# A change to a kernel

A Trainium2 kernel in raw Bass. Each change is traced through the code before it is run; then its result is given, and at the end why.

## The inputs

From the reference program:

~~~python
D_MODEL = 1024
BATCH = 1
SEQ = 512
DEPTH = 2
HEAD_DIM = 64
D_MIX = D_MODEL
DN_HEADS = 6
DN_WIDTH = DN_HEADS * HEAD_DIM
FX_HEADS = 6
FX_WIDTH = FX_HEADS * HEAD_DIM
POOL_GROUPS = 4
POOL_WIDTH = D_MIX - DN_WIDTH - FX_WIDTH
POOL_GROUP_DIM = POOL_WIDTH // POOL_GROUPS
POOL_WINDOWS = (2, 4, 8, 16)
CONV_WIDTH = 4
DN_CHUNK = 64
FX_BLOCK = 128
D_FF = 2816
N_EXPERTS = 8
TOP_K = 2
D_FF_EXPERT = 1536
N_DENSE = (DEPTH + 1) // 2
N_MOE = DEPTH // 2
EPS = 1e-6
N_IN = 4 * DN_WIDTH + 2 * DN_HEADS + 3 * FX_WIDTH + FX_HEADS + POOL_WIDTH
F32 = jnp.float32
DEPTH_2 = 1
CHUNK = 64
N_MEM = 256
A_HEADS = 8
A_HEAD_DIM = 64
A_WIDTH = A_HEADS * A_HEAD_DIM
DECAY_LORA = 64
AAA_LORA = 64
GATE_LORA = 128
LNX_EPS = 64e-5
B_BLOCKS = 8
B_WIDTH = 512
B_BLOCK_DIM = B_WIDTH // B_BLOCKS
B_CONV = 4
LRU_C = 8.0
X_HEADS = 4
X_HEAD_DIM = D_MODEL // X_HEADS
FFN_CONV = 3
NORM_EPS = 1e-6
RWKV_COLS = 3 * A_WIDTH + DECAY_LORA + AAA_LORA + GATE_LORA
_drawn_inputs = setup_inputs
def setup_inputs(seed=0):
    out = dict(first_inputs(seed))
    for name, value in second_inputs(seed + 1).items():
        if name != "x":
            out[name + "_2"] = value
    return out
def setup_inputs(seed=0):
    import zlib
    import numpy as np
    out = dict(_drawn_inputs(seed))
    spreads = {}
    factors = {'fx_qnorm': 3.849,
     'fx_knorm': 3.444,
     'b_in_2': 2.725,
     'k_k_2': 8.0,
     'k_a_2': 3.254,
     'lnx_g_2': 4.09,
     'lnx_b_2': 8.0,
     'conv_b_b_2': 3.892,
     'b_rg_a_2': 8.0,
     'b_rg_x_2': 8.0,
     'norm_x_g_2': 8.0,
     'norm_mem_g_2': 7.849,
     'ffn_conv_b_2': 33.618,
     'norm_ffn_g_2': 8.0}
    for name, (base, spread) in spreads.items():
        noise = np.random.default_rng([zlib.crc32(name.encode()), seed]).standard_normal(out[name].shape)
        drawn = base * np.exp(spread * noise) if base else spread * noise
        out[name] = __import__('jax').numpy.asarray(drawn.astype(out[name].dtype))
    for name, factor in factors.items():
        out[name] = (out[name] * factor).astype(out[name].dtype)
    return out
~~~

## The kernel

This version passes the check below. Parts that the changes do not touch are left out, as marked.

~~~python
import math
from contextlib import ExitStack
import concourse.bass as bass
from concourse import mybir
F32 = mybir.dt.float32
F32R = mybir.dt.float32r
ALU = mybir.AluOpType
ACT = mybir.ActivationFunctionType
AX = mybir.AxisListType
P = 128
T = 512
D = 1024
DT = D // P
TT = T // P
# ... lines 15 to 32 left out
        self.m, self.nc, self.what, self.sems, self.tensors = m, m.nc, m.name(what), [], 0
    def sb(self, name, shape, dt=F32):
        self.tensors += 1
        return self.enter_context(self.nc.sbuf_tensor(f"{self.what}_{self.tensors}_{name}", shape, dt))
    def banks(self, n=8):
        return self.enter_context(self.nc.psum_tensor(f"{self.what}_psum", [P, n, BANK], F32))
    def sem(self, name):
        s = self.m.free_sems.pop() if self.m.free_sems else self.nc.alloc_semaphore(f"{name}_{self.what}_{len(self.sems)}")
        self.sems.append(s)
        return s
# ... lines 43 to 85 left out
def setup_phase(m, persist):
# ... lines 87 to 90 left out
    m.ident = persist.sb("ident", [P, P])
# ... lines 92 to 101 left out
    with Phase(m, "setup") as ph:
        stage = ph.sb("stage", [P, stages, P])
        xs = ph.sb("xs", [P, TT, D])
        ps = ph.banks()
        zeroed, filled, const, masked = ph.sem("zeroed"), ph.sem("filled"), ph.sem("const"), ph.sem("masked")
        x_landed, turned, copied = ph.sem("x_landed"), ph.sem("turned"), ph.sem("copied")
        block = ph.enter_context(nc.Block())
# ... lines 109 to 134 left out
        def _(sp):
            sp.dma_start(xs[:, :, :], m.ins["x"][0].rearrange("(t p) d -> p t d", p=P)).then_inc(x_landed, 16)
            sp.wait_ge(zeroed, 1)
            for s, r, k, o, width, src in places:
                sp.dma_start(stage[r:r + k, s, o:o + width], src).then_inc(filled, 16)
# ... lines 140 to 156 left out
        def _(dve):
            for n, (kind, k) in enumerate(jobs):
                dve.wait_ge(turned, n + 1)
                dst, w = (m.xT[:, k, :], T) if kind == "x" else (m.params[:, k * P:(k + 1) * P], P)
                dve.tensor_copy(dst, ps[:, n % 8, 0:w]).then_inc(copied, 1)
# ... lines 162 to 165 left out
    def __init__(self, m, ph, ps, x, gain, hi, lo, nt=DT, n=T, full=None):
# ... lines 167 to 170 left out
        self.squared, self.summed, self.root, self.done, self.rounded = (
            ph.sem(s) for s in ("squared", "summed", "root", "normed", "norm_rounded"))
# ... lines 173 to 200 left out
    def __init__(self, m, ph, ps, x, gain, hi, lo, n=T, full=None, rstd=None, keep=None):
# ... lines 202 to 250 left out
        self.rounded, self.done = ph.sem("y_rounded"), ph.sem("y_done")
# ... lines 252 to 279 left out
        block = ph.enter_context(nc.Block())
        @block.scalar
        def _(act):
            norm.roots(act)
            norm.round_tiles(act)
        @block.tensor
        def _(pe):
            norm.sum_up(pe)
        @block.vector
        def _(dve):
            norm.scale(dve)
            norm.rest_tiles(dve)
# ... lines 292 to 300 left out
        self.after, self.tiles_a_group = after, tiles_a_group
        self.taken, self.base = None, None
# ... lines 303 to 320 left out
def dense_phase(m, make_jobs, what="dense", first=None):
    nc = m.nc
    with Phase(m, what) as ph:
# ... lines 324 to 326 left out
        ps = ph.banks()
        landed = [[ph.sem(f"landed{s}{q}") for q in range(2)] for s in range(2)]
        first = first and first(ph, ps[:, 7:8])
        rounded, split, full, taken = (ph.sem(s) for s in ("rounded", "split", "full", "taken"))
        jobs = make_jobs(ph, ps, first)
        block = ph.enter_context(nc.Block())
# ... lines 333 to 343 left out
        def place(j, i, k):
# ... lines 345 to 367 left out
            def _(pool):
                first.add_up(pool)
# ... lines 370 to 461 left out
def swiglu_jobs(m, ph, ps, buffers, norm, gate, up, down, ft, first):
    hid_hi, hid_lo, s, h = buffers
    scaled, silu_done, h_done, h_rounded = (ph.sem(n) for n in ("scaled", "silu_done", "h_done", "h_rounded"))
# ... lines 465 to 504 left out
    m.before = persist.sb("before", [P, CH])
# ... lines 506 to 510 left out
def make_masks(m, pool, done):
    n = 0
    def step(ins):
        nonlocal n
        n += 1
        ins.then_inc(done, 1)
        pool.wait_ge(done, n)
    def keep(view, base, pattern, mult, op=ALU.is_ge, fill=0.0):
        step(pool.affine_select(out=view, in_=view, compare_op=op, fill=fill, base=base, pattern=pattern,
                                channel_multiplier=mult))
    halves = (slice(0, CH), slice(CH, P))
    for mask, base in ((m.upto, 0), (m.before, -1)):
# ... lines 523 to 548 left out
def chunk_phase(m, r):
# ... lines 550 to 552 left out
    with Phase(m, "chunk") as ph:
# ... lines 554 to 556 left out
        ps = ph.banks()
# ... lines 558 to 564 left out
        block = ph.enter_context(nc.Block())
# ... lines 566 to 571 left out
        def place(s, out, bank, t):
# ... lines 573 to 750 left out
        ps = ph.banks()
        u_full, u_new, s_full, s_dec, s_new = (ph.sem(s) for s in ("u_full", "u_new", "s_full", "s_dec", "s_new"))
        held = ph.sb("held", [P, pairs, HD])
        block = ph.enter_context(nc.Block())
# ... lines 755 to 810 left out
        ps = ph.banks()
        begun, full, kept = ph.sem("begun"), ph.sem("full"), ph.sem("kept")
        block = ph.enter_context(nc.Block())
# ... lines 814 to 838 left out
        def _(dve):
            for p in range(pairs):
                dve.wait_ge(full, p + 1)
                y = r.y_t[:, p, :].rearrange("p (t h n) -> p h t n", t=TT, h=2)
                new = ps[:, 2 * p:2 * p + 2, 0:TT * CH].rearrange("p h (t n) -> p h t n", t=TT)
                if r.decayed:
                    dve.tensor_copy(y, new).then_inc(kept, 1)
                else:
                    dve.tensor_tensor(y, y, new, ALU.add).then_inc(kept, 1)
def turn_part(m, ph, ps, pairs, n=T, banks=8):
    nt = n // P
    tiles = [(src, dst, tile) for src, dst, k in pairs for tile in range(k)]
    turned, kept = ph.sem("turned"), ph.sem("kept")
    def tensor(pe):
        for k, (src, _, tile) in enumerate(tiles):
# ... lines 854 to 859 left out
        for k, (_, dst, tile) in enumerate(tiles):
# ... lines 861 to 867 left out
        block = ph.enter_context(m.nc.Block())
        @block.tensor
        def _(pe):
            turn.tensor(pe)
        @block.vector
        def _(dve):
            turn.vector(dve)
# ... lines 875 to 884 left out
def add_job(m, w, ps, nf=2):
# ... lines 886 to 896 left out
def woven_phase(m, what, make_groups, first, make_aside):
    nc = m.nc
    with Phase(m, what) as ph:
# ... lines 900 to 902 left out
        ps = ph.banks()
        landed = [ph.sem(f"landed{s}") for s in range(3)]
        norm = first(ph, ps[:, 7:8])
        rounded, split, full, taken = (ph.sem(s) for s in ("rounded", "split", "full", "taken"))
        groups = make_groups(ph, ps, norm)
        aside = make_aside(ph, ps, taken)
        block = ph.enter_context(nc.Block())
        halves = [(g, k) for g in range(len(groups)) for k in range(2)]
        N = len(halves)
        bank = lambda g: 4 * (g % 2)
        landed_by, total = [], [0, 0, 0]
        for h, (g, _) in enumerate(halves):
# ... lines 915 to 929 left out
        def _(pool):
            norm.add_up(pool)
            aside.gpsimd(pool)
# ... lines 933 to 991 left out
def dn_aside(m, ph, ps, taken, l, mix, s, r, fx):
# ... lines 993 to 1006 left out
        ph.sem(n) for n in ("tap", "conv", "silu", "squared", "summed", "logged", "rooted", "normed"))
    (fsquared, fsummed, flogged, frooted, fnormed) = (
        ph.sem(n) for n in ("fsquared", "fsummed", "flogged", "frooted", "fnormed"))
    g_act, g_dve, rows_done, spread, made, turned, kept = (
        ph.sem(n) for n in ("g_act", "g_dve", "rows_done", "spread", "made", "turned", "kept"))
# ... lines 1012 to 1176 left out
    def step(dve, ins):
        steps[0] += 1
        ins.then_inc(pooled, 1)
        dve.wait_ge(pooled, steps[0])
# ... lines 1181 to 1335 left out
def forget_attention_part(m, ph, ps, r, fx, masked):
    H, PIECES = 6, 6 * TT
    q, k, v, v_tok, o_t, q_even, k_even = fx.q, fx.k, fx.v, fx.v_tok, fx.o, fx.q_even, fx.k_even
    prob, prob_t = (m.nc.alloc_sbuf_tensor_at(m.name(n), [P, DT, T], F32, offset=at) for n, at in (("prob", m.hi_at), ("prob_t", m.lo_at)))
    top, total = ph.sb("top", [P, 2, TT]), ph.sb("total", [P, 2, TT])
    v_turned, v_kept, even_copied, even_own, odd_own, odd_keys = (
        ph.sem(s) for s in ("v_turned", "v_kept", "even_copied", "even_own", "odd_own", "odd_keys"))
    scored, causal, topped, exped, inverse, normed, turned, kept, out_full, out_kept = (
        ph.sem(s) for s in ("scored", "causal", "topped", "exped", "inverse", "normed", "turned", "kept", "out_full", "out_kept"))
# ... lines 1345 to 1474 left out
def dn_core_phase(m, layer, r, fx):
    nc = m.nc
    pairs, L = 3, 6
    with Phase(m, "core") as ph:
# ... lines 1479 to 1482 left out
        ps = ph.banks()
# ... lines 1484 to 1492 left out
        weighed, squared, summed, rooted, normed = (ph.sem(s) for s in ("weighed", "squared", "summed", "rooted", "normed"))
        attention = forget_attention_part(m, ph, ps, r, fx, masked)
        block = ph.enter_context(nc.Block())
# ... lines 1496 to 1685 left out
        def _(act):
            for k in range(2):
                act.activation(own(1, k), r.rhs_rows[0:HD, :], ACT.Copy, scale=r.row_of_head[0:HD, 2 + k:3 + k]).then_inc(own_1, 1)
# ... lines 1689 to 1692 left out
            for p in range(pairs):
                act.wait_ge(swapped, p + 1)
                act.wait_ge(masked, p + 1)
                act.activation(nt[:, p], one(4 + p % 2), ACT.Copy).then_inc(nt_swapped, 1)
            attention.scalar(act, -1)
            for n, (l, p) in enumerate(order):
# ... lines 1699 to 1701 left out
                act.activation(p1[:, p], one(n % 2), ACT.Copy).then_inc(p1_kept, 1)
                attention.scalar(act, n)
            for p in range(pairs):
                act.wait_ge(w_full, p + 1)
                act.activation(r.w_t[:, p, :].rearrange("p (t h n) -> p h t n", t=TT, h=2), two(0), ACT.Copy).then_inc(w_kept, 1)
# ... lines 1707 to 1719 left out
        def _(dve):
# ... lines 1721 to 1788 left out
            for p in range(pairs):
                dve.wait_ge(y_kept, p + 1)
                dve.scalar_tensor_tensor(out=r.z_t[:, p, :], in0=r.y_t[:, p, :], scalar=col(m, f"dn_onorm_{layer}"), in1=r.z_t[:, p, :],
                                         op0=ALU.mult, op1=ALU.mult).then_inc(weighed, 1)
            dve.wait_ge(rooted, 2)
            dve.wait_ge(weighed, pairs)
# ... lines 1795 to 1817 left out
            r.last = s.sb("last", [P, 3, NCH])
# ... lines 1819 to 1847 left out
def router_phase(m, prob, chosen, h, x_tok):
    nc = m.nc
    E = EXPERTS
    with Phase(m, "router") as ph:
# ... lines 1852 to 1856 left out
        ps = ph.banks()
        landed, lower_done, parts, full, centred, exped, v_done, turned, kept = (
            ph.sem(s) for s in ("landed", "lower_done", "parts", "full", "centred", "exped", "v_done", "turned", "kept"))
        block = ph.enter_context(nc.Block())
        @block.sync
        def _(sp):
            sp.dma_start(w[:, :, :], k_major(m.ins["router"][0])).then_inc(landed, 16)
        @block.gpsimd
        def _(pool):
            pool.memset(lower[:, :, :, :], 1.0).then_inc(lower_done, 1)
            pool.wait_ge(lower_done, 1)
            pool.affine_select(out=lower[:, :, :, :], in_=lower[:, :, :, :], compare_op=ALU.is_ge, fill=0.0, base=-1,
                               pattern=[[0, TT], [1, E], [-1, E]], channel_multiplier=0).then_inc(lower_done, 1)
        @block.scalar
        def _(act):
            act.wait_ge(landed, 16)
            act.activation(w_hi[:, :, :], w[:, :, :], ACT.Copy).then_inc(parts, 1)
            def keep(tiles):
                for k in tiles:
                    act.wait_ge(turned, k + 1)
                    act.activation(x_tok[:, :, k * P:(k + 1) * P], ps[:, 4 + k % 4, :].rearrange("p (t n) -> p t n", t=TT),
                                   ACT.Copy).then_inc(kept, 1)
            keep(range(0, 4))
            act.wait_ge(centred, 1)
            act.activation(prob[:, :, :], prob[:, :, :], ACT.Exp).then_inc(exped, 1)
            keep(range(4, DT))
        @block.tensor
        def _(pe):
            def turn(tiles):
                for k in tiles:
                    if k >= 4:
                        pe.wait_ge(kept, k - 3)
                    for t in range(TT):
                        last = pe.transpose(ps[:, 4 + k % 4, t * P:(t + 1) * P], h[:, k, t * P:(t + 1) * P], m.ident[:, :])
                    last.then_inc(turned, 1)
# ... lines 1892 to 1903 left out
        def _(dve):
            n = 0
            def step(ins):
                nonlocal n
                n += 1
                ins.then_inc(v_done, 1)
                dve.wait_ge(v_done, n)
# ... lines 1911 to 1915 left out
            dve.tensor_tensor(prob[:, :, :], logits[:, :, :], top[:, :].unsqueeze(2).to_broadcast([P, TT, E]),
                              ALU.subtract).then_inc(centred, 1)
            for t in range(TT):
# ... lines 1919 to 1921 left out
                step(dve.tensor_tensor(ties[:, t], other, own, ALU.is_equal))
# ... lines 1923 to 1925 left out
            step(dve.tensor_reduce(chosen[:, :, :], above[:, :, :, :], AX.X, ALU.add))
            step(dve.tensor_scalar(chosen[:, :, :], chosen[:, :, :], 2.0, None, ALU.is_lt))
            dve.wait_ge(exped, 1)
            step(dve.tensor_tensor(prob[:, :, :], prob[:, :, :], chosen[:, :, :], ALU.mult))
            step(dve.tensor_reduce(top[:, :], prob[:, :, :], AX.X, ALU.add))
            step(dve.reciprocal(top[:, :], top[:, :]))
# ... lines 1932 to 1957 stand in the diff
                for t in range(TT):
                    last = pe.transpose(ps[0:E, b, t * P:(t + 1) * P], src[:, t, :], m.ident[:, :])
                last.then_inc(turned, 1)
            pe.wait_ge(v_done, ENDS)
            pe.matmul(ps[0:E, 2, 0:1], m.upto[0:E, 0:E], tiles[0:E, :], start=True, stop=True).then_inc(ended, 1)
            pe.wait_ge(v_done, ENDS + 7)
# ... lines 1964 to 1969 left out
            last.then_inc(made, 1)
            pe.matmul(ps[0:1, 5, 0:N], expert[0:E, :], mine[0:E, :], start=True, stop=True)
            pe.matmul(ps[0:1, 6, 0:1], m.ones[0:E, 0:1], tiles[0:E, :], start=True, stop=True).then_inc(made, 1)
        @block.vector
        def _(dve):
            n = 0
            def step(ins):
                nonlocal n
# ... lines 1978 to 1984 stand in the diff
            step(dve.memset(one[0:E, :], 1.0))
            dve.wait_ge(turned, 2)
            step(dve.tensor_copy(chosen_t[0:E, :], ps[0:E, 0, :]))
            step(dve.tensor_copy(prob_t[0:E, :], ps[0:E, 1, :]))
# ... lines 1989 to 1994 left out
            assert n == ENDS
            dve.wait_ge(ended, 1)
# ... lines 1997 to 1999 left out
            step(dve.tensor_scalar(before[0:E, :], item[0:E, :], begin[0:E, :], None, ALU.is_ge))
            step(dve.tensor_tensor(mine[0:E, :], mine[0:E, :], before[0:E, :], ALU.mult))
            step(dve.tensor_scalar(shift[0:E, :], item[0:E, :], begin[0:E, :], -float(P), ALU.subtract, ALU.mult))
# ... lines 2003 to 2013 stand in the diff
    U = A + B
    SLOT_A, SLOT_B = DT * BANK, 6 * BANK
    halves = lambda v: SLOT_A // 2 if v % U < A else SLOT_B // 2
# ... lines 2017 to 2021 left out
    assert ITEMS < ITEM_COLS
    with Phase(m, "experts") as ph:
        raw = [ph.sb(f"raw{s}", [P, SLOT_A]) for s in range(2)]
# ... lines 2025 to 2041 stand in the diff
            return eng.value_load(table[0:1, ITEM_COLS:ITEM_COLS + 1], min_val=1, max_val=ITEMS)
        @block.sync
        def _(sp):
            def load(i, v, e):
                slot = v % 2
                c = v % U
                for q in range(2):
                    sp.wait_ge(split, i * (2 * U) + (2 * v + (2 if c < 2 else q + 1)))
                    if c < A:
                        dst = raw[slot][:, :].rearrange("p (o k n) -> p o k n", o=1, k=DT)
                        rows = slice(q * (DT // 2), (q + 1) * (DT // 2))
                        sp.dma_start(dst[:, :, rows, :], (gate, up)[c % 2][:, bass.ds(e, 1), rows, c // 2 * BANK:(c // 2 + 1) * BANK]
                                     ).then_inc(landed[slot][q], 16)
                    else:
                        half, part = down_units[c - A]
                        dst = raw[slot][:, 0:SLOT_B].rearrange("p (o k n) -> p o k n", o=1, k=6)
                        rows = slice(3 * q, 3 * q + 3)
                        sp.dma_start(dst[:, :, rows, :],
                                     down[:, bass.ds(e, 1), part, rows, half * BANK:(half + 1) * BANK]).then_inc(landed[slot][q], 16)
            load(0, 0, sp.value_load(table[0:1, 0:1], min_val=0, max_val=EXPERTS - 1))
            with sp.Fori(0, items(sp)) as i:
                expert = lambda: sp.value_load(table[0:1, bass.ds(i, 1)], min_val=0, max_val=EXPERTS - 1)
                e = expert()
                for v in range(1, A):
                    load(i, v, e)
                e = expert()
                for v in range(A, U):
                    load(i, v, e)
# ... lines 2070 to 2075 stand in the diff
                n = halves(v)
                act.wait_ge(landed[v % 2][q], landed_by(i, v))
                if q == 0:
                    act.wait_ge(used, i * U + (v + 1))
                s = slice(q * n, (q + 1) * n)
# ... lines 2081 to 2087 stand in the diff
            round_gathered(0)
            with act.Fori(0, items(act)) as i:
                def round_result(half):
                    act.wait_ge(used, i * U + (U - 2 + half + 3))
                    act.activation(y_hi[:, half, :], ps[:, 6 + half, :], ACT.Copy, scale=slot_weight[:, 0:1]).then_inc(y_rounded, 1)
                for v in range(U):
                    round_half(i, v + 1, 0)
                    if v == U - 1:
                        round_result(1)
                    round_half(i, v + 1, 1)
                    if v < A and v % 2 == 0:
# ... lines 2099 to 2115 stand in the diff
            def rest_half(i, v, q):
                n = halves(v)
                s = slice(q * n, (q + 1) * n)
                dve.wait_ge(rounded, i * (2 * U) + (2 * v + q + 1))
                dve.tensor_tensor(w_lo[v % 2][:, s], raw[v % 2][:, s], w_hi[v % 2][:, s].bitcast(F32),
                                  ALU.subtract).then_inc(split, 1)
            def rest_gathered(n):
                for b in range(2):
                    dve.wait_ge(xg_rounded, n + (b + 1))
                    dve.tensor_tensor(xg_lo[:, 4 * b:4 * b + 4, :], four(4 + b), xg_hi[:, 4 * b:4 * b + 4, :].bitcast(F32),
                                      ALU.subtract).then_inc(xg_done, 1)
# ... lines 2127 to 2137 stand in the diff
            with dve.Fori(0, items(dve)) as i:
                def rest_result(half):
                    dve.wait_ge(y_rounded, i * 2 + (half + 1))
                    dve.scalar_tensor_tensor(out=y_lo[:, half, :], in0=ps[:, 6 + half, :], scalar=slot_weight[:, 0:1],
                                             in1=y_hi[:, half, :].bitcast(F32), op0=ALU.mult, op1=ALU.subtract).then_inc(y_done, 1)
                def add(tiles):
                    for d in tiles:
                        dve.wait_ge(added_full, i * DT + (d + 1))
                        dve.tensor_tensor(m.xT[:, d, :], m.xT[:, d, :], ps[:, add_bank[d], :], ALU.add).then_inc(added, 1)
                for v in range(U):
                    rest_half(i, v + 1, 0)
                    if v == U - 1:
                        rest_result(1)
# ... lines 2151 to 2156 stand in the diff
                        dve.wait_ge(silu_done, i * PAIRS + (j + 2))
                        dve.tensor_tensor(h[:, :], h[:, :], ps[:, 1, :], ALU.mult).then_inc(h_done, 1)
                    if v in (2, 4, 6):
                        j = v // 2 - 1
# ... lines 2161 to 2193 stand in the diff
                for v in range(U):
                    slot = v % 2
                    kt = DT if v < A else 6
                    if v == 0:
                        pe.wait_ge(xg_done, i * 2 + 2)
                    if v < A:
                        pe.wait_ge(h_done if v % 2 else silu_done, i * PAIRS + (v // 2 + 1))
                        out, lhs, first, begin, end = ps[:, v % 2, :], (xg_hi, xg_lo), 0, True, True
                    else:
                        half, part = down_units[v - A]
                        if part == 0:
                            pe.wait_ge(ht_done, i * PAIRS + 4)
                        else:
                            pe.wait_ge(ht_done, i * PAIRS + PAIRS + 2)
                        out, lhs, first, begin, end = ps[:, 6 + half, :], (ht_hi, ht_lo), 6 * part, part == 0, part == 1
                    for k in range(kt):
                        if k % (kt // 2) == 0:
                            pe.wait_ge(split, i * (2 * U) + (2 * v + k // (kt // 2) + 5))
                        cols = slice(k * BANK, (k + 1) * BANK)
                        pe.matmul(out, lhs[1][:, first + k, :], w_hi[slot][:, cols], start=begin and k == 0, stop=False)
# ... lines 2214 to 2230 stand in the diff
                    if d == 2:
                        pe.wait_ge(xg_done, i * 2 + 4)
                    if d >= 6:
                        pe.wait_ge(added, i * DT + (DT + d - 5))
                    cols = slice((d % 4) * P, (d % 4 + 1) * P)
# ... lines 2236 to 2252 stand in the diff
    wa, wx = ph.sb("wa", [P, N, HD]), ph.sb("wx", [P, N, HD])
    xb, ga, gx, mult = (ph.sb(n, [P, N, T]) for n in ("xb", "ga", "gx", "mult"))
    lam, neg = ph.sb("lam", [P, N]), ph.sb("neg", [P, N])
    gelu, out, landed, conv, lam_a, lam_v, full, sig, v_done, a_done = (
        ph.sem(s) for s in ("gelu", "out", "landed", "conv", "lam_a", "lam_v", "full", "sig", "v_done", "a_done"))
    lam_cols = m.params[:, m.columns["lru_lambda"]:m.columns["lru_lambda"] + N]
    def sync(sp):
        for w, src in ((wa, "w_rg_a_2"), (wx, "w_rg_x_2")):
            sp.dma_start(w[:, :, :], i[src][0].rearrange("(j k) c d -> (k c) j d", k=2)).then_inc(landed, 16)
# ... lines 2262 to 2269 left out
    def scalar(act):
# ... lines 2271 to 2294 left out
        for j in range(N):
            act.wait_ge(v_done, 4 + 2 * (j + 1))
            act.activation(hi[:, j, :], xb[:, j, :], ACT.Copy).then_inc(out, 1)
# ... lines 2298 to 2313 left out
    def vector(dve):
        n = 0
        def step(ins):
            nonlocal n
            n += 1
            ins.then_inc(v_done, 1)
            dve.wait_ge(v_done, n)
# ... lines 2321 to 2336 left out
    N = 14
# ... lines 2338 to 2352 left out
def rg_and_shift_phase(m, px, py, hi, lo, rw):
    with Phase(m, "rg") as ph:
        rg = rg_part(m, ph, ph.banks(), px, py, hi, lo)
        shift = rw_shift_part(m, ph, rw)
        block = ph.enter_context(m.nc.Block())
        @block.sync
        def _(sp):
            rg.sync(sp)
        @block.tensor
        def _(pe):
            rg.tensor(pe)
        @block.scalar
        def _(act):
            rg.scalar(act)
            shift.scalar(act)
        @block.vector
        def _(dve):
            rg.start(dve)
            shift.vector(dve)
            rg.vector(dve)
def rw_lora_phase(m, rw, ld, a, g):
    nc = m.nc
    i = m.ins
    with Phase(m, "rw_lora") as ph:
        wa, wg = ph.sb("wa", [P, 4 * P]), ph.sb("wg", [P, 4 * P])
        ps = ph.banks()
        landed, full, kept, scaled = (ph.sem(s) for s in ("landed", "full", "kept", "scaled"))
        block = ph.enter_context(nc.Block())
        @block.sync
        def _(sp):
            sp.dma_start(wa[0:HD, :], i["w_lora_up_2"][0]).then_inc(landed, 16)
            sp.dma_start(wa[HD:P, :], i["a_lora_up_2"][0]).then_inc(landed, 16)
            sp.dma_start(wg[:, :], i["g_lora_up_2"][0]).then_inc(landed, 16)
        @block.tensor
        def _(pe):
            pe.wait_ge(landed, 48)
            for n in range(12):
                q, j = n // 4, n % 4
                cols = slice(j * P, (j + 1) * P)
                if q == 2:
                    pe.wait_ge(kept, j + 1)
                lhs, rhs = ((wa[0:HD, cols], rw[0:HD, 12, :]), (wa[HD:P, cols], rw[HD:P, 12, :]), (wg[:, cols], rw[:, 13, :]))[q]
                pe.matmul(ps[:, n % 8, :], lhs, rhs, start=True, stop=True).then_inc(full, 1)
        @block.scalar
        def _(act):
            for n in range(12):
                q, j = n // 4, n % 4
                act.wait_ge(full, n + 1)
                if q == 2:
                    act.activation(g[:, j, :], ps[:, n % 8, :], ACT.Copy).then_inc(kept, 1)
                else:
                    dst, name = ((ld, "w0"), (a, "a0"))[q]
                    act.activation(dst[:, j, :], ps[:, n % 8, :], ACT.Sigmoid, bias=col(m, name, j)).then_inc(kept, 1)
        @block.vector
        def _(dve):
            for j in range(4):
                dve.wait_ge(kept, j + 1)
                dve.tensor_scalar(ld[:, j, :], ld[:, j, :], -math.exp(-0.5), None, ALU.mult).then_inc(scaled, 1)
def rw_keys_phase(m, rw, a, kk, b, bonus_rows):
    nc = m.nc
    N = 4
    r, k = rw[:, 0:4], rw[:, 4:8]
    with Phase(m, "rw_keys") as ph:
        sq = ph.sb("sq", [P, N, T])
        one_less = ph.sb("one_less", [P, N])
        ps = ph.banks()
        v_done, a_done, summed = (ph.sem(s) for s in ("v_done", "a_done", "summed"))
        block = ph.enter_context(nc.Block())
# ... lines 2421 to 2424 left out
        def _(act):
            act.wait_ge(v_done, N)
            act.activation(sq[:, :, :], kk[:, :, :], ACT.Square).then_inc(a_done, 1)
            act.wait_ge(v_done, LENGTHS)
            act.activation(sq[:, :, :], sq[:, :, :], ACT.Ln, scale=2.0 ** 30).then_inc(a_done, 1)
            act.wait_ge(a_done, 2)
            act.activation(sq[:, :, :], sq[:, :, :], ACT.Exp, scale=-0.5).then_inc(a_done, 1)
        @block.tensor
        def _(pe):
            pe.wait_ge(a_done, 1)
            for j in range(N):
                pe.matmul(ps[:, j, :], m.pair_ones[:, :], sq[:, j, :], start=True, stop=True).then_inc(summed, 1)
            pe.wait_ge(v_done, STEPS)
            for j in range(N):
                pe.matmul(ps[:, N + j, :], m.pair_ones[:, :], sq[:, j, :], start=True, stop=True).then_inc(summed, 1)
        @block.vector
        def _(dve):
            n = 0
            def step(ins):
                nonlocal n
                n += 1
                ins.then_inc(v_done, 1)
                dve.wait_ge(v_done, n)
# ... lines 2448 to 2465 left out
def rw_scale_part(m, ph, rw, ld, kk, b, bd, kd, last):
    N = 4
    r, k = rw[:, 0:4], rw[:, 4:8]
    run, e = ph.sb("run", [P, N, T]), ph.sb("e", [P, N, T])
    scanned, before, a_done, v_done = (ph.sem(s) for s in ("scanned", "before", "a_done", "v_done"))
# ... lines 2471 to 2477 left out
    def vector(dve):
        n = 0
        def step(ins):
            nonlocal n
            n += 1
            ins.then_inc(v_done, 1)
            dve.wait_ge(v_done, n)
# ... lines 2485 to 2500 left out
    return Part(scalar=scalar, vector=vector, steps=v_done)
def rw_scale_and_turn_phase(m, rw, ld, kk, b, bd, kd, v, r):
    N = 4
    with Phase(m, "rw_scale") as ph:
        ps = ph.banks()
        scale = rw_scale_part(m, ph, rw, ld, kk, b, bd, kd, r.last)
        turned, kept = ph.sem("turned"), ph.sem("kept")
        block = ph.enter_context(m.nc.Block())
# ... lines 2509 to 2512 left out
        def _(pe):
            for n, (src, _, j, steps) in enumerate(tiles):
                if steps:
                    pe.wait_ge(scale.steps, steps)
                if n >= 8:
                    pe.wait_ge(kept, n - 7)
                for t in range(TT):
                    last = pe.transpose(ps[:, n % 8, t * P:(t + 1) * P], src[:, j, t * P:(t + 1) * P], m.ident[:, :])
                last.then_inc(turned, 1)
        @block.scalar
        def _(act):
            scale.scalar(act)
            for n, (_, dst, j, _) in enumerate(tiles):
                act.wait_ge(turned, n + 1)
                act.activation(dst[:, :, j * P:(j + 1) * P], ps[:, n % 8, :].rearrange("p (t n) -> p t n", t=TT),
                               ACT.Copy).then_inc(kept, 1)
        @block.vector
        def _(dve):
            scale.vector(dve)
def rw_out_phase(m, y, v, bonus, g, hi, lo):
    nc = m.nc
    N = 4
    with Phase(m, "rw_out") as ph:
        sq = ph.sb("sq", [P, N, T])
        lnx_eps = ph.sb("lnx_eps", [P, 1])
        ps = ph.banks()
        v_done, a_done, summed, eps_done = (ph.sem(s) for s in ("v_done", "a_done", "summed", "eps_done"))
        block = ph.enter_context(nc.Block())
        @block.gpsimd
        def _(pool):
            pool.memset(lnx_eps[:, :], 64e-5).then_inc(eps_done, 1)
        @block.tensor
        def _(pe):
            for j in range(N):
                pe.matmul(ps[:, j, :], m.pair_ones[:, :], y[:, j, :], start=True, stop=True).then_inc(summed, 1)
            pe.wait_ge(a_done, 1)
            for j in range(N):
                pe.matmul(ps[:, N + j, :], m.pair_ones[:, :], sq[:, j, :], start=True, stop=True).then_inc(summed, 1)
        @block.scalar
        def _(act):
            act.wait_ge(v_done, 1)
            act.activation(sq[:, :, :], y[:, :, :], ACT.Square).then_inc(a_done, 1)
            act.wait_ge(summed, 2 * N)
            act.wait_ge(eps_done, 1)
            act.activation(sq[:, :, :], ps[:, N:2 * N, :], ACT.Ln, scale=1.0 / HD, bias=lnx_eps[:, 0:1]).then_inc(a_done, 1)
            act.wait_ge(a_done, 2)
            act.activation(sq[:, :, :], sq[:, :, :], ACT.Exp, scale=-0.5).then_inc(a_done, 1)
            act.wait_ge(v_done, 2 + 2 * N + 1)
            act.activation(hi[:, :, :], y[:, :, :], ACT.Copy).then_inc(a_done, 1)
# ... lines 2562 to 2564 left out
            def step(ins):
                nonlocal n
                n += 1
                ins.then_inc(v_done, 1)
                dve.wait_ge(v_done, n)
# ... lines 2570 to 2614 left out
            r.last = s.sb("last", [P, 4, NCH])
# ... lines 2616 to 2676 left out
def memory_phase(m, mem_t, hi, lo):
    nc = m.nc
    M = 2 * P
    with Phase(m, "memory") as ph:
        rows = ph.sb("rows", [P, 2, D])
        ps = ph.banks()
        norm = Norm(m, ph, ps[:, 7:8], mem_t, "norm_mem_g", hi, lo, DT, M)
        landed, turned, kept = ph.sem("landed"), ph.sem("turned"), ph.sem("kept")
        block = ph.enter_context(nc.Block())
        @block.sync
        def _(sp):
            for t in range(2):
                sp.dma_start(rows[:, t, :], m.ins["mem_2"][0, t * P:(t + 1) * P, :]).then_inc(landed, 16)
        @block.tensor
        def _(pe):
            pe.wait_ge(landed, 32)
            for k in range(DT):
                if k >= 7:
                    pe.wait_ge(kept, k - 6)
                for t in range(2):
                    last = pe.transpose(ps[:, k % 7, t * P:(t + 1) * P], rows[:, t, k * P:(k + 1) * P], m.ident[:, :])
                last.then_inc(turned, 1)
            norm.sum_up(pe)
        @block.vector
        def _(dve):
            for k in range(DT):
                dve.wait_ge(turned, k + 1)
                dve.tensor_copy(mem_t[:, k, :], ps[:, k % 7, 0:M]).then_inc(kept, 1)
            dve.wait_ge(kept, DT)
            norm.scale(dve)
            norm.rest_tiles(dve)
        @block.scalar
        def _(act):
            act.wait_ge(kept, DT)
            norm.roots(act)
            norm.round_tiles(act)
def cross_attention_phase(m, q, k, v_tok, o_t):
    nc = m.nc
    H, M = 4, 256
    with Phase(m, "cross") as ph:
        prob, prob_t = ph.sb("prob", [P, TT, M]), ph.sb("prob_t", [P, 2, T])
        top, total = ph.sb("top", [P, TT]), ph.sb("total", [P, TT])
        ps = ph.banks()
        scored, topped, exped, inverse, normed, turned, kept, out_full, out_kept = (
            ph.sem(s) for s in ("scored", "topped", "exped", "inverse", "normed", "turned", "kept", "out_full", "out_kept"))
        block = ph.enter_context(nc.Block())
# ... lines 2723 to 2781 left out
def cross_mixer(m):
    i = m.ins
    M = 256
# ... lines 2785 to 2841 left out
def final_phase(m, x, gain):
    nc = m.nc
    with Phase(m, "final") as ph:
# ... lines 2845 to 2847 left out
        ps = ph.banks()
        squared, summed, root, scaled, turned, copied, stored = (
            ph.sem(s) for s in ("squared", "summed", "root", "scaled", "turned", "copied", "stored"))
        block = ph.enter_context(nc.Block())
        pieces = [(half, t) for half in range(2) for t in range(TT)]
        @block.scalar
        def _(act):
            for k in range(DT):
                act.activation(sq[:, k, :], x[:, k, :], ACT.Square).then_inc(squared, 1)
            act.wait_ge(summed, 1)
            act.activation(rstd[:, :], ps[:, 7, :], ACT.Ln, scale=1.0 / D, bias=m.eps[:, 0:1]).then_inc(root, 1)
            act.wait_ge(root, 1)
            act.activation(rstd[:, :], rstd[:, :], ACT.Exp, scale=-0.5).then_inc(root, 1)
            for n, (half, t) in enumerate(pieces):
                act.wait_ge(turned, n + 1)
                act.activation(rows[:, t, half * BANK:(half + 1) * BANK], ps[:, n, :], ACT.Copy).then_inc(copied, 1)
# ... lines 2864 to 2875 left out
        def _(dve):
            dve.wait_ge(root, 2)
            for k in range(DT):
                dve.scalar_tensor_tensor(out=x[:, k, :], in0=x[:, k, :], scalar=col(m, gain, k), in1=rstd[:, :],
                                         op0=ALU.mult, op1=ALU.mult).then_inc(scaled, 1)
        @block.sync
        def _(sp):
            for n, (half, t) in enumerate(pieces):
                cols = slice(half * BANK, (half + 1) * BANK)
                sp.wait_ge(copied, n + 1)
                sp.dma_start(m.out[0, t * P:(t + 1) * P, cols], rows[:, t, cols]).then_inc(stored, 16)
            sp.wait_ge(stored, 16 * len(pieces))
# ... lines 2888 to 2911 left out
~~~

## The check

Each version is built for the chip and then run in the instruction-level simulator with its race detector on. The run must end, and the outputs must be finite and agree with the reference within bounds. A version can fail by a data race, a semaphore race, a deadlock, NaN or inf, wrong values, a read of memory that it has not written, or a refusal by the build. The simulator fills memory that was never written with NaN and refuses most reads of bytes that still belong to an earlier tile.

## Change 1, to the kernel above

~~~diff
--- before.py
+++ after.py
@@ -1932,26 +1932,34 @@
             step(dve.tensor_tensor(prob[:, :, :], prob[:, :, :], top[:, :].unsqueeze(2).to_broadcast([P, TT, E]), ALU.mult))
 ITEMS = (2 * T + EXPERTS * (P - 1)) // P
 ITEM_COLS = 16
-def items_phase(m, prob, chosen, place, weight, table, slots):
+def items_phase(m, prob, chosen, x_tok, x_rows, place, lists, table, slots, tokens):
     nc = m.nc
     E, N = EXPERTS, ITEM_COLS
     assert ITEMS <= N
     with Phase(m, "items") as ph:
         ints = ph.sb("ints", [P, P], mybir.dt.int32)
         rows_i, first_i = ph.sb("rows_i", [P, N], mybir.dt.int32), ph.sb("first_i", [P, 1], mybir.dt.int32)
+        tokens_i, own_i = ph.sb("tokens_i", [P, T], mybir.dt.int32), ph.sb("own_i", [P, TT, N], mybir.dt.int32)
         item, expert = ph.sb("item", [P, N]), ph.sb("expert", [P, 1])
         chosen_t, prob_t, run, one = (ph.sb(n, [P, T]) for n in ("chosen_t", "prob_t", "run", "one"))
         tiles, more, begin, end = (ph.sb(n, [P, 1]) for n in ("tiles", "more", "begin", "end"))
         mine, before, shift = (ph.sb(n, [P, N]) for n in ("mine", "before", "shift"))
         ps = ph.banks()
-        counted, turned, v_done, ended, made = (ph.sem(s) for s in ("counted", "turned", "v_done", "ended", "made"))
+        counted, turned, v_done, ended, made, stored = (ph.sem(s) for s in ("counted", "turned", "v_done", "ended", "made", "stored"))
         block = ph.enter_context(nc.Block())
-        ENDS = 8 + 2 * (TT - 1) + 1
+        ENDS = 10 + 2 * (TT - 1) + 1
         @block.gpsimd
         def _(pool):
             pool.iota(ints[:, :], [[1, P]], base=1, channel_multiplier=0).then_inc(counted, 1)
             pool.iota(rows_i[:, :], [[1, N]], base=0, channel_multiplier=0).then_inc(counted, 1)
             pool.iota(first_i[:, :], [[0, 1]], base=0, channel_multiplier=1).then_inc(counted, 1)
+            pool.iota(tokens_i[:, :], [[1, T]], base=0, channel_multiplier=0).then_inc(counted, 1)
+            pool.iota(own_i[:, :, :], [[P, TT], [0, N]], base=0, channel_multiplier=1).then_inc(counted, 1)
+        @block.sync
+        def _(sp):
+            for t in range(TT):
+                sp.dma_start(x_rows[t * P:(t + 1) * P, :], x_tok[:, t, :]).then_inc(stored, 16)
+            sp.wait_ge(stored, 16 * TT)
         @block.tensor
         def _(pe):
             for b, src in enumerate((chosen, prob)):
@@ -1978,7 +1986,9 @@
                 n += 1
                 ins.then_inc(v_done, 1)
                 dve.wait_ge(v_done, n)
-            dve.wait_ge(counted, 3)
+            dve.wait_ge(counted, 5)
+            step(dve.tensor_copy(tokens[:, :], tokens_i[:, :]))
+            step(dve.tensor_copy(lists[:, :, :, 0], own_i[:, :, :]))
             step(dve.tensor_copy(slots[:, :], ints[:, :]))
             step(dve.tensor_copy(item[:, :], rows_i[:, :]))
             step(dve.tensor_copy(expert[:, :], first_i[:, :]))
@@ -2003,11 +2013,11 @@
             step(dve.tensor_tensor(shift[0:E, :], shift[0:E, :], mine[0:E, :], ALU.mult))
             dve.wait_ge(made, 1)
             step(dve.tensor_copy(place[:, :, :], ps[:, 3, 0:TT * N].rearrange("p (t n) -> p t n", t=TT)))
-            step(dve.tensor_copy(weight[:, :, :], ps[:, 4, 0:TT * N].rearrange("p (t n) -> p t n", t=TT)))
+            step(dve.tensor_copy(lists[:, :, :, 1], ps[:, 4, 0:TT * N].rearrange("p (t n) -> p t n", t=TT)))
             dve.wait_ge(made, 2)
             step(dve.tensor_copy(table[0:1, 0:N], ps[0:1, 5, 0:N]))
             step(dve.tensor_copy(table[0:1, N:N + 1], ps[0:1, 6, 0:1]))
-def experts_phase(m, x_tok, place, weight, table, slots):
+def experts_phase(m, x_rows, place, lists, table, slots, tokens):
     nc = m.nc
     PAIRS = 3
     A, B = 2 * PAIRS, 4
@@ -2025,17 +2035,20 @@
         w_hi = [ph.sb(f"w_hi{s}", [P, SLOT_A], F32R) for s in range(2)]
         w_lo = [ph.sb(f"w_lo{s}", [P, SLOT_A], F32R) for s in range(2)]
         pick, back, slot_weight = ph.sb("pick", [P, TT, P]), ph.sb("back", [P, T], F32R), ph.sb("slot_weight", [P, 1])
+        of_slot, row_of_slot = ph.sb("of_slot", [P, 2]), ph.sb("row_of_slot", [P, 1], mybir.dt.uint32)
+        xg = ph.sb("xg", [P, D])
         xg_hi, xg_lo = ph.sb("xg_hi", [P, DT, P], F32R), ph.sb("xg_lo", [P, DT, P], F32R)
         h = ph.sb("h", [P, BANK])
         ht_hi, ht_lo = ph.sb("ht_hi", [P, 2 * A, P], F32R), ph.sb("ht_lo", [P, 2 * A, P], F32R)
         y_hi, y_lo = ph.sb("y_hi", [P, 2, BANK], F32R), ph.sb("y_lo", [P, 2, BANK], F32R)
         ps = ph.banks()
         landed = [[ph.sem(f"landed{s}{q}") for q in range(2)] for s in range(2)]
-        (rounded, split, used, picked, gathered, xg_rounded, xg_done, back_full, back_kept, silu_done, h_done, h_turned,
-         ht_rounded, ht_done, y_rounded, y_done, added_full, added) = (
-            ph.sem(s) for s in ("rounded", "split", "used", "picked", "gathered", "xg_rounded", "xg_done", "back_full",
-                                "back_kept", "silu_done", "h_done", "h_turned", "ht_rounded", "ht_done", "y_rounded", "y_done",
-                                "added_full", "added"))
+        (rounded, split, used, picked, listed, list_kept, rows_asked, xg_turned, xg_rounded, xg_done, back_made, weighed, silu_done,
+         h_done, h_turned, ht_rounded, ht_done, y_rounded, y_done, added_full, added) = (
+            ph.sem(s) for s in ("rounded", "split", "used", "picked", "listed", "list_kept", "rows_asked", "xg_turned", "xg_rounded",
+                                "xg_done", "back_made", "weighed", "silu_done", "h_done", "h_turned", "ht_rounded", "ht_done",
+                                "y_rounded", "y_done", "added_full", "added"))
+        rows_landed = nc.alloc_semaphore(f"rows_landed_{ph.what}")
         block = ph.enter_context(nc.Block())
         four = lambda bank: ps[:, bank, :].rearrange("p (a n) -> p a n", a=4)
         def items(eng):
@@ -2070,6 +2083,17 @@
                 load(i, U, sp.value_load(table[0:1, 1:][:, bass.ds(i, 1)], min_val=0, max_val=EXPERTS - 1))
         def landed_by(i, v):
             return i * (16 * U // 2) + 16 * (v // 2 + 1)
+        @block.gpsimd
+        def _(pool):
+            def fetch(n):
+                pool.wait_ge(list_kept, n * 2 + 2)
+                pool.wait_ge(xg_turned, n * 2 + 2)
+                pool.sem_inc(rows_asked, 1)
+                pool.indirect_dma_start(xg[:, :], None, x_rows[:, :], bass.IndirectOffsetOnAxis(ap=row_of_slot[:, 0:1], axis=0)
+                                        ).then_inc(rows_landed, 16)
+            fetch(0)
+            with pool.Fori(0, items(pool)) as i:
+                fetch(i + 1)
         @block.scalar
         def _(act):
             def round_half(i, v, q):
@@ -2081,7 +2105,7 @@
                 act.activation(w_hi[v % 2][:, s], raw[v % 2][:, s], ACT.Copy).then_inc(rounded, 1)
             def round_gathered(n):
                 for b in range(2):
-                    act.wait_ge(gathered, n + (b + 1))
+                    act.wait_ge(xg_turned, n + (b + 3))
                     act.activation(xg_hi[:, 4 * b:4 * b + 4, :], four(4 + b), ACT.Copy).then_inc(xg_rounded, 1)
             round_half(0, 0, 0)
             round_half(0, 0, 1)
@@ -2099,17 +2123,13 @@
                         act.wait_ge(used, i * U + (v + 3))
                         act.wait_ge(h_turned, i * PAIRS + (v // 2 + 1))
                         act.activation(h[:, :], ps[:, 0, :], ACT.Silu).then_inc(silu_done, 1)
-                    if v == 0:
-                        act.wait_ge(back_full, i + 1)
-                        act.activation(back[:, :], ps[:, 3, :], ACT.Copy).then_inc(back_kept, 1)
-                        act.activation(slot_weight[:, :], ps[:, 6, 0:1], ACT.Copy).then_inc(back_kept, 1)
                     if v in (2, 4, 6):
                         j = v // 2 - 1
                         act.wait_ge(h_turned, i * PAIRS + (j + 2))
                         act.activation(ht_hi[:, 4 * j:4 * j + 4, :], four(2 + j % 2), ACT.Copy).then_inc(ht_rounded, 1)
                     if v == U - 2:
                         round_gathered(i * 2 + 2)
-                        act.wait_ge(back_kept, i * 2 + 2)
+                        act.wait_ge(weighed, i + 1)
                         round_result(0)
         @block.vector
         def _(dve):
@@ -2127,11 +2147,17 @@
             def picks(column):
                 for t in range(TT):
                     dve.tensor_scalar(pick[:, t, :], slots[:, :], place[:, t, column], None, ALU.is_equal).then_inc(picked, 1)
+            def keep_list(n):
+                dve.wait_ge(listed, n + 1)
+                dve.tensor_copy(of_slot[:, :], ps[:, 3, 0:2]).then_inc(list_kept, 1)
+                dve.tensor_copy(row_of_slot[:, :], ps[:, 3, 0:1]).then_inc(list_kept, 1)
             dve.nop().then_inc(split, 4)
             dve.nop().then_inc(h_done, 1)
             dve.nop().then_inc(ht_done, 2)
             dve.nop().then_inc(added, DT)
+            dve.nop().then_inc(xg_turned, 2)
             picks(slice(0, 1))
+            keep_list(0)
             rest_half(0, 0, 0)
             rest_half(0, 0, 1)
             rest_gathered(0)
@@ -2151,6 +2177,16 @@
                         dve.wait_ge(added, i * DT + DT)
                         add(range(0, 2))
                     rest_half(i, v + 1, 1)
+                    if v == 0:
+                        dve.wait_ge(list_kept, i * 2 + 2)
+                        dve.tensor_scalar(back[:, :], tokens[:, :], of_slot[:, 0:1], None, ALU.is_equal).then_inc(back_made, 1)
+                        dve.tensor_copy(slot_weight[:, :], of_slot[:, 1:2]).then_inc(weighed, 1)
+                        picks(bass.ds(i + 1, 1))
+                    if v == 3:
+                        dve.wait_ge(weighed, i + 1)
+                        dve.wait_ge(back_made, i + 1)
+                        dve.wait_ge(rows_landed, i * 16 + 16)
+                        keep_list(i + 1)
                     if v < A and v % 2:
                         j = v // 2
                         dve.wait_ge(used, i * U + (v + 3))
@@ -2161,33 +2197,34 @@
                         dve.wait_ge(ht_rounded, i * PAIRS + (j + 1))
                         dve.tensor_tensor(ht_lo[:, 4 * j:4 * j + 4, :], four(2 + j % 2), ht_hi[:, 4 * j:4 * j + 4, :].bitcast(F32),
                                           ALU.subtract).then_inc(ht_done, 1)
-                    if v == A:
-                        dve.wait_ge(back_full, i + 1)
-                        picks(bass.ds(i + 1, 1))
                     if v == U - 2:
                         rest_gathered(i * 2 + 2)
                         rest_result(0)
                 add(range(2, DT))
         @block.tensor
         def _(pe):
-            def gather(n):
+            def list_slots(n):
                 pe.wait_ge(picked, n * TT + TT)
+                for t in range(TT):
+                    last = pe.matmul(ps[:, 3, 0:2], pick[:, t, :], lists[:, t, bass.ds(n, 1), :], start=t == 0, stop=t == TT - 1)
+                last.then_inc(listed, 1)
+            def turn_rows(n):
+                pe.wait_ge(rows_landed, n * 16 + 16)
                 for b in range(2):
                     for d in range(4 * b, 4 * b + 4):
-                        for t in range(TT):
-                            last = pe.matmul(ps[:, 4 + b, (d % 4) * P:(d % 4 + 1) * P], x_tok[:, t, d * P:(d + 1) * P], pick[:, t, :],
-                                             start=t == 0, stop=t == TT - 1)
-                    last.then_inc(gathered, 1)
+                        last = pe.transpose(ps[:, 4 + b, (d % 4) * P:(d % 4 + 1) * P], xg[:, d * P:(d + 1) * P], m.ident[:, :])
+                    last.then_inc(xg_turned, 1)
             pe.nop().then_inc(used, 2)
             pe.nop().then_inc(h_turned, 1)
             pe.nop().then_inc(silu_done, 1)
-            gather(0)
+            list_slots(0)
+            turn_rows(0)
             with pe.Fori(0, items(pe)) as i:
                 def turn(j):
                     pe.wait_ge(h_done, i * PAIRS + (j + 2))
                     pe.wait_ge(ht_done, i * PAIRS + (j + 1))
                     if j == 1:
-                        pe.wait_ge(back_kept, i * 2 + 2)
+                        pe.wait_ge(list_kept, i * 2 + 4)
                     for a in range(4):
                         last = pe.transpose(ps[:, 2 + j % 2, a * P:(a + 1) * P], h[:, a * P:(a + 1) * P], m.ident[:, :])
                     last.then_inc(h_turned, 1)
@@ -2214,17 +2251,14 @@
                         pe.matmul(out, lhs[0][:, first + k, :], w_lo[slot][:, cols], start=False, stop=False)
                         last = pe.matmul(out, lhs[0][:, first + k, :], w_hi[slot][:, cols], start=False, stop=end and k == kt - 1)
                     last.then_inc(used, 1)
-                    if v == 0:
+                    if v == 2:
                         pe.wait_ge(added, i * DT + DT)
-                        for t in range(TT):
-                            pe.matmul(ps[:, 6, 0:1], pick[:, t, :], weight[:, t, bass.ds(i, 1)], start=t == 0, stop=t == TT - 1)
-                        for t in range(TT):
-                            last = pe.transpose(ps[:, 3, t * P:(t + 1) * P], pick[:, t, :], m.ident[:, :])
-                        last.then_inc(back_full, 1)
+                        list_slots(i + 1)
                     if v in (2, 4, 6):
                         turn(v // 2 - 1)
                     if v == A + 1:
-                        gather(i + 1)
+                        turn_rows(i + 1)
+                pe.wait_ge(back_made, i + 1)
                 for d in range(DT):
                     if d % 4 == 0:
                         pe.wait_ge(y_done, i * 2 + (d // 4 + 1))
@@ -2236,17 +2270,19 @@
                     pe.matmul(ps[:, add_bank[d], :], y_lo[:, d // 4, cols], back[:, :], start=True, stop=False)
                     pe.matmul(ps[:, add_bank[d], :], y_hi[:, d // 4, cols], back[:, :], start=False, stop=True).then_inc(added_full, 1)
 def moe_phase(m):
+    x_rows = m.nc.dram_tensor("x_rows", [T, D], F32).ap()
     with Phase(m, "moe") as s:
-        x_tok = s.sb("x_tok", [P, TT, D])
-        place, weight = (s.sb(n, [P, TT, ITEM_COLS]) for n in ("place", "weight"))
+        place, lists = s.sb("place", [P, TT, ITEM_COLS]), s.sb("lists", [P, TT, ITEM_COLS, 2])
         table, slots = s.sb("table", [1, ITEM_COLS + 1], mybir.dt.int32), s.sb("slots", [P, P])
+        tokens = s.sb("tokens", [P, T])
         with Phase(m, "moe2") as s2:
+            x_tok = s2.sb("x_tok", [P, TT, D])
             h = s2.sb("h", [P, DT, T])
             prob, chosen = (s2.sb(n, [P, TT, EXPERTS]) for n in ("prob", "chosen"))
             norm_phase(m, m.xT, "norm2_1", m.act_hi, m.act_lo, full=h)
             router_phase(m, prob, chosen, h, x_tok)
-            items_phase(m, prob, chosen, place, weight, table, slots)
-        experts_phase(m, x_tok, place, weight, table, slots)
+            items_phase(m, prob, chosen, x_tok, x_rows, place, lists, table, slots, tokens)
+        experts_phase(m, x_rows, place, lists, table, slots, tokens)
 def rg_part(m, ph, ps, px, py, hi, lo):
     i = m.ins
     N = 4
~~~

### Trace

1. Inventory, in diff order.
   - `items_phase`: new `tokens_i`, `own_i`, semaphore `stored`; `ENDS` 8 to 10; two more iotas; a sync block storing `x_tok` to DRAM `x_rows`.
   - DVE there: `counted` wait 3 to 5, two more copies; weights go to `lists[..., 1]`.
   - `experts_phase`: new `of_slot`, `row_of_slot`, `xg`; semaphores renamed, and `rows_landed` allocated apart.
   - New gpsimd block: `fetch` by indirect DMA.
   - ACT: waits on `xg_turned`; the copies of `back` and `slot_weight` are gone; waits on `weighed`.
   - DVE: `keep_list`, a nop on `xg_turned`, `back`/`slot_weight`/`picks` at v=0, `keep_list` at v=3.
   - PE: `list_slots` (bank 3), `turn_rows` (banks 4, 5); the `added` wait moves from v=0 to v=2; new `back_made` wait.
   - `moe_phase`: `x_tok` moves into the inner phase; `lists`, `tokens` and `x_rows` are new.

2. Does `ENDS` still count? Two `step` calls precede the older ones, so 8 becomes 10. `assert n == ENDS` checks it, and the `ENDS + 7` wait moves with it. `counted` gets five increments from one engine, all needed for 5.

3. Contents. `own_i` uses `[[P, TT], [0, N]]` with multiplier 1: t*128+p, shape [128,4,16], matching `lists[:, :, :, 0]`. The store puts `x_tok[:, t, :]` in rows t*128..t*128+127, so row index and token id agree. `tokens` holds 0..511 in every partition. All bytes of `lists` are written: column 0 by this copy, column 1 from bank 4.

4. Is `x_rows` complete before the gather? `sp.wait_ge(stored, 16 * TT)` waits for 64 from four DMAs, the full total, which the Trainium skill's DMA page requires before landed data may be trusted. The gather is in a later phase's block. `x_tok` came from the router phase and is not needed by `experts_phase` now.

5. `list_slots` values. `pick[:, t, :]` is [token, slot]; the product over four t gives [slot, 2]: token id and weight. These are fp32 operands and one pick per slot, so ids to 511 come out exact. An empty slot yields id 0, weight 0: it fetches row 0, sets `back` at token 0, and `y_hi`, `y_lo` are scaled by 0, contributing zero. The moving operand has dims [128,1,2] against output [128,2]: two elements a partition each, no partition step in a later dim. Whether the builder insists on equal rank is not printed.

6. Last index: ITEMS = 2040//128 = 15, ITEM_COLS = 16. `list_slots(i + 1)` and `picks` reach 15 at most, within bounds. That extra list is a prefetch whose values are never added.

7. Start-up. DVE: nop gives `xg_turned` 2; picks give `picked` 4; `keep_list(0)` waits `listed` 1. PE: `list_slots(0)` waits 4, gives 1. DVE then gives `list_kept` 2. Pool waits `list_kept` 2 and `xg_turned` 2, issues the DMA. PE waits `rows_landed` 16, transposes, `xg_turned` 3 and 4. ACT `round_gathered(0)` waits 3 and 4. No cycle.

8. Can PE increments meet a wait meant for the nop on `xg_turned`? PE's first one follows `rows_landed` 16, which follows pool's wait for 2. The nop is therefore always first. `rows_asked` is only incremented.

9. Middle trip i. `fetch(i+1)` waits `list_kept` 2i+4 (the v=3 `keep_list`) and `xg_turned` 2i+4 (the end of `turn_rows(i)`), so `xg` is free. `turn_rows(i+1)` at v=7 waits 16i+32. ACT at v=8 waits 2i+5, 2i+6: exactly the new pair. For i=0 these are 4, 4, 32, 5, 6; for i=14, 32, 32, 256, 33, 34.

10. Could `row_of_slot` change while a DMA reads it? At v=3 DVE waits `rows_landed` 16i+16 before `keep_list(i+1)`; `of_slot` readers are closed by `weighed` and `back_made` i+1. At most one gather is in flight on `rows_landed`, so mixed partial counts cannot satisfy it.

11. Deadlock around v=2 and v=3? PE after v=2 needs `added` 8i+8 (the previous trip) and `picked` 4i+8 (DVE v=0). Both precede DVE's v=2 wait on `ht_rounded`, which needs PE's `turn(0)` after `list_slots`. PE's v=4 matmuls need `split` from `rest_half(i, 4, q)`, issued before `keep_list` at v=3; `turn(1)` then waits `list_kept` 2i+4. Every wait points backward.

12. Bank 3. `list_slots(i+1)` follows the previous trip's adds, and `picked` 4i+8 comes after `keep_list(i)` read the bank. Old `turn(1)` data was consumed before the previous down matmuls through `ht_done`. The next writer, `turn(1)`, waits for both DVE reads.

13. Removed `added` wait at v=0. If `add_bank` names bank 1, could PE's v=1 matmul overwrite an add still unread? The table is left out. PE at v=1 waits `split` 20i+7: 4 from the nop, then `rest_half(i,1,0)` is the 20i+3rd. DVE issues that half after `add(range(2, DT))`, and the skill states VectorE's queue is strict FIFO, its next operation starting after the pipe drains. For v=2 the same wait chain holds. Bank 0 at v=0 was already ahead of the old wait. Banks 2, 3, 6 and later 4, 5 come after the moved wait.

14. `pick` is rewritten at v=0 after DVE waited `listed` i+1, when PE's reads are over; the transposes of `pick` are gone. `back` is rewritten after DVE met all eight `added_full` of the previous trip, so PE has finished reading it; PE's new reads wait `back_made`. `slot_weight` is rewritten after `y_rounded` 2i. ACT waits `weighed`, DVE waited it at v=3.

15. Legality. `back` is F32R written by DVE with exact 0/1. `row_of_slot` is converted from PSUM to uint32 in SBUF by DVE. The indirect DMA goes out on gpsimd, as the skill's DMA page asks, SBUF destination, DRAM source. Banks 4, 5 receive four 128-column transposes each, 2 KiB. Space in the experts phase falls: 16 KiB of `x_tok` leaves, `xg` 4 KiB and `tokens` 2 KiB come.

16. Weighing. No fault was followed to a failure. The riskiest new access is the gather through `row_of_slot` into a reused `xg`; it is closed by `pool.wait_ge(xg_turned, n * 2 + 2)` and `dve.wait_ge(rows_landed, i * 16 + 16)`. What remains is the builder's view of the three-dim operand in `list_slots` and the unseen `add_bank`. The forecast is a pass.

Verdict before the run: it passes the check (chance of passing: 77 in 100).

### Result

The version passed the check. It also gave the right result on a Trainium2 chip.

## Why change 1 passed

A near version deadlocked:

~~~text
DeadlockException: Deadlock detected!
simulate(): machine quiescent with 31 timeline(s) still parked — deadlock:
  core 0 I-10938: parked on SemWait { wait: SyncWait { sync_type: semaphore, id: 112, ant_name: Some("squared_proj_5_5"), wait_mode: sem_ge_reg, wait_value: None, wait_reg: Some("Pool_tmp_10934") }, receive_overhead_ns: 8 }
  core 0 I-11009: parked on SemWait { wait: SyncWait { sync_type: semaphore, id: 104, ant_name: Some("x_landed_setup_2_4"), wait_mode: sem_ge_reg, wait_value: None, wait_reg: Some("Activation_tmp_11005") }, receive_overhead_ns: 4 }
[cut]
~~~

From that version to this one:

~~~diff
--- before.py
+++ after.py
@@ -2044,9 +2044,10 @@
         ps = ph.banks()
         landed = [[ph.sem(f"landed{s}{q}") for q in range(2)] for s in range(2)]
-        (rounded, split, used, picked, listed, list_kept, rows_landed, xg_turned, xg_rounded, xg_done, back_made, weighed, silu_done,
+        (rounded, split, used, picked, listed, list_kept, rows_asked, xg_turned, xg_rounded, xg_done, back_made, weighed, silu_done,
          h_done, h_turned, ht_rounded, ht_done, y_rounded, y_done, added_full, added) = (
-            ph.sem(s) for s in ("rounded", "split", "used", "picked", "listed", "list_kept", "rows_landed", "xg_turned", "xg_rounded",
+            ph.sem(s) for s in ("rounded", "split", "used", "picked", "listed", "list_kept", "rows_asked", "xg_turned", "xg_rounded",
                                 "xg_done", "back_made", "weighed", "silu_done", "h_done", "h_turned", "ht_rounded", "ht_done",
                                 "y_rounded", "y_done", "added_full", "added"))
+        rows_landed = nc.alloc_semaphore(f"rows_landed_{ph.what}")
         block = ph.enter_context(nc.Block())
         four = lambda bank: ps[:, bank, :].rearrange("p (a n) -> p a n", a=4)
@@ -2088,5 +2089,5 @@
                 pool.wait_ge(list_kept, n * 2 + 2)
                 pool.wait_ge(xg_turned, n * 2 + 2)
-                pool.wait_ge(picked, TT)
+                pool.sem_inc(rows_asked, 1)
                 pool.indirect_dma_start(xg[:, :], None, x_rows[:, :], bass.IndirectOffsetOnAxis(ap=row_of_slot[:, 0:1], axis=0)
                                         ).then_inc(rows_landed, 16)
@@ -2179,5 +2180,4 @@
                     if v == 0:
                         dve.wait_ge(list_kept, i * 2 + 2)
-                        dve.wait_ge(added, i * DT + DT + 2)
                         dve.tensor_scalar(back[:, :], tokens[:, :], of_slot[:, 0:1], None, ALU.is_equal).then_inc(back_made, 1)
                         dve.tensor_copy(slot_weight[:, :], of_slot[:, 1:2]).then_inc(weighed, 1)
~~~

The easiest place to break was the new `v == 0` block on DVE. It rewrites `back`, `slot_weight` and `pick`, which looks as if it should wait for the previous trip's adds. It needs no wait on `added`: DVE's own queue has already passed those adds, each after its `added_full` wait, and `dve.wait_ge(list_kept, i * 2 + 2)` asks for 2 increments a trip that precede it.

The near version also had `dve.wait_ge(added, i * DT + DT + 2)` there. The nop gives `added` 8, and every other increment printed comes from `add` on DVE. In trip 0, at `v == 0`, `added` is 8 and the wait asks for 10. The next two increments come from `add(range(0, 2))`, later on the same queue, at `v == U - 1`. DVE waits for itself. From the code: a queue cannot meet a wait with increments it issues after that wait.

The message fits. Pool is parked on a register-valued wait, likely `list_kept` at 4 in `fetch(1)`, which needs the `keep_list` at `v == 3`. The printed names are not those of this phase, likely because `sem` reuses freed semaphores, and DVE's own line is cut, so the mapping is likely. The near version's behaviour on the chip is not run. This version passed both.

The trace in hindsight. Step 11 decided it: every wait in the trip is met by earlier work, and step 14 showed that `back` needs no wait on `added`, because DVE has already passed the eight `added_full` waits. Recounted, steps 2, 9, 10 and 12 hold, among them 32, 32, 256, 33, 34 for i=14.

Step 13 is false in "its next operation starting after the pipe drains": the VectorE page adds that a next operation that is not held starts earlier. The `split` chain itself, 20i+7, is counted right. That step also rests on the left-out `add_bank`; the pass settles it for the simulator, and the chip gave the right result. Step 5's doubt about the three-dim operand is settled: the build took it.

To carry over. When work moves to an earlier point of a pipelined loop, compare each wait's value with what has been issued by then. A wait on a semaphore that only the same queue raises must not ask for increments that come later in that trip.
